# A change to a kernel

A Trainium2 kernel in raw Bass. Each change is traced through the code before it is run; then its result is given, and at the end why.

## The inputs

From the reference program:

~~~python
D_MODEL = 1024
BATCH = 1
SEQ = 512
DEPTH = 1
EXPAND = 2
D_MIX = EXPAND * D_MODEL
HEAD_DIM = 64
D_SSM = D_MIX // 2
D_ATT = D_MIX - D_SSM
H_SSM = D_SSM // HEAD_DIM
H_ATT = D_ATT // HEAD_DIM
SSM_GROUPS = 2
SSM_HPG = H_SSM // SSM_GROUPS
D_STATE = 128
CONV_K = 4
CONV_DIM = D_SSM + 2 * SSM_GROUPS * D_STATE
SSD_CHUNK = 128
DT_MIN = 0.001
DT_MAX = 0.1
ATT_BLOCK = 128
N_EXPERT_GROUPS = 4
EXPERTS_PER_GROUP = 8
N_EXPERTS = N_EXPERT_GROUPS * EXPERTS_PER_GROUP
D_EXPERT = D_MODEL // 4
TOP_K_IN_GROUP = 2
EPS = 1e-6
OFF_Z = 0
OFF_XBC = OFF_Z + D_SSM
OFF_DT = OFF_XBC + CONV_DIM
OFF_Q = OFF_DT + H_SSM
OFF_K = OFF_Q + D_ATT
OFF_V = OFF_K + D_ATT
OFF_F = OFF_V + D_ATT
IN_COLS = OFF_F + H_ATT
kernel_name = "hybrid_ssd_fox_hmoe"
_drawn_inputs = setup_inputs
def setup_inputs(seed: int = 0) -> dict:
    key = jax.random.key(seed)
    ks = jax.random.split(key, 24)
    f32 = jnp.float32
    nrm = lambda k, shp, sc: (jax.random.normal(k, shp, f32) * sc).astype(f32)
    gain = lambda k, shp: 1.0 + 0.05 * jax.random.normal(k, shp, f32)
    dt0 = jnp.exp(jax.random.uniform(ks[5], (DEPTH, H_SSM), f32, np.log(DT_MIN), np.log(DT_MAX)))
    return {
        "x": jax.random.normal(ks[0], (BATCH, SEQ, D_MODEL), f32),
        "norm_mix_w": gain(ks[1], (DEPTH, D_MODEL)),
        "w_in": nrm(ks[2], (DEPTH, D_MODEL, IN_COLS), D_MODEL ** -0.5),
        "conv_w": nrm(ks[3], (DEPTH, CONV_K, CONV_DIM), CONV_K ** -0.5),
        "conv_b": nrm(ks[4], (DEPTH, CONV_DIM), 0.01),
        "dt_bias": dt0 + jnp.log(-jnp.expm1(-dt0)),
        "a_log": jnp.log(jax.random.uniform(ks[6], (DEPTH, H_SSM), f32, 1.0, 16.0)),
        "d_skip": gain(ks[7], (DEPTH, H_SSM)),
        "ssm_norm_w": gain(ks[8], (DEPTH, D_SSM)),
        "q_norm_w": gain(ks[9], (DEPTH, HEAD_DIM)),
        "k_norm_w": gain(ks[10], (DEPTH, HEAD_DIM)),
        "fox_f_bias": 3.0 + 0.5 * jax.random.normal(ks[11], (DEPTH, H_ATT), f32),
        "att_out_norm_w": gain(ks[12], (DEPTH, D_ATT)),
        "w_out": nrm(ks[13], (DEPTH, D_MIX, D_MODEL), D_MIX ** -0.5),
        "norm_ffn_w": gain(ks[14], (DEPTH, D_MODEL)),
        "w_router_group": nrm(ks[15], (DEPTH, D_MODEL, N_EXPERT_GROUPS), D_MODEL ** -0.5),
        "b_router_group": nrm(ks[16], (DEPTH, N_EXPERT_GROUPS), 0.01),
        "w_router_expert": nrm(ks[17], (DEPTH, D_MODEL, N_EXPERTS), D_MODEL ** -0.5),
        "b_router_expert": nrm(ks[18], (DEPTH, N_EXPERTS), 0.01),
        "w_expert_gate": nrm(ks[19], (DEPTH, N_EXPERTS, D_MODEL, D_EXPERT), D_MODEL ** -0.5),
        "w_expert_up": nrm(ks[20], (DEPTH, N_EXPERTS, D_MODEL, D_EXPERT), D_MODEL ** -0.5),
        "w_expert_down": nrm(ks[21], (DEPTH, N_EXPERTS, D_EXPERT, D_MODEL), D_EXPERT ** -0.5),
    }
def setup_inputs(seed=0):
    import zlib
    import numpy as np
    out = dict(_drawn_inputs(seed))
    spreads = {}
    factors = {'conv_b': 4.764, 'b_router_group': 7.827, 'b_router_expert': 6.448}
    for name, (base, spread) in spreads.items():
        noise = np.random.default_rng([zlib.crc32(name.encode()), seed]).standard_normal(out[name].shape)
        drawn = base * np.exp(spread * noise) if base else spread * noise
        out[name] = __import__('jax').numpy.asarray(drawn.astype(out[name].dtype))
    for name, factor in factors.items():
        out[name] = (out[name] * factor).astype(out[name].dtype)
    return out
~~~

## The kernel

This version passes the check below. Parts that the changes do not touch are left out, as marked.

~~~python
from contextlib import ExitStack
import concourse.bass as bass
from concourse import mybir
ALU = mybir.AluOpType
ACT = mybir.ActivationFunctionType
AX = mybir.AxisListType.X
F32 = mybir.dt.float32
F32R = mybir.dt.float32r
BF16 = mybir.dt.bfloat16
I32 = mybir.dt.int32
P = 128
D = 1024
T = 512
TC = T // P
KC = D // P
H = 16
HD = 64
# ... lines 18 to 25 left out
NG, NEG = 4, 8
NE = NG * NEG
DE = 256
EPS = 1e-6
MASKED = -1e30
CAP = 64
NPAIR = NE // 2
# ... lines 33 to 36 left out
BLK = 512
RAW = 6
HL = 10
# ... lines 40 to 43 left out
N_Z, N_XBC, N_QK, N_V, N_SO, N_AO, N_END = 0, 8, 20, 36, 44, 52, 60
# ... lines 45 to 50 left out
NSTEP = NU // 2
def attention_steps(n, k):
    first, end = ((max(0, i) * NSTEP + 53) // 54 for i in ((n - N_SO) * KC + k, (n - N_SO) * KC + k + 1))
    return range(min(first, NSTEP), min(end, NSTEP))
CV_MIX, CV_SSM, CV_ATT, CV_TAP, CV_CB, CV_Q, CV_K, CV_FFN, CV_N = 0, 8, 16, 24, 72, 84, 85, 86, 94
def hybrid_layer(nc, x, norm_mix_w, w_in, conv_w, conv_b, dt_bias, a_log, d_skip, ssm_norm_w, q_norm_w, k_norm_w,
# ... lines 57 to 60 left out
    slots_dram = nc.dram_tensor("slots", [T * NE, 4], I32).ap()
    slots_by_pos = slots_dram.rearrange("(s e) w -> s (e w)", e=NE)
    with ExitStack() as ctx:
# ... lines 64 to 75 left out
        def sem(name):
            if name not in sems:
                sems[name] = ctx.enter_context(nc.semaphore(name))
            return sems[name]
# ... lines 80 to 89 left out
        m.update(overlay("region_s", 51,
                         [("hTl", [P, KC, T], F32R), ("Btm", [P, TC, 256], F32), ("BC", [P, 4, T], F32),
                          ("up", [P, 2, T + 3], F32), ("acc", [P, 2, T], F32), ("xs", [P, 2, T], F32)],
                         [("pad_x", [P, 33 * 256], F32), ("xTl", [P, KC, T], F32R)],
                         [("pad_s", [P, 28 * 256], F32), ("dec", [P, 2, BLK], F32), ("M", [P, 2, BLK], F32), ("Xs", [P, DS], F32),
                          ("Hst", [P, DS], F32), ("y", [P, DS], F32), ("yo", [P, BLK], F32), ("cbs", [P, 256], F32)],
                         [("pad_y", [P, 16 * 256], F32), ("syTh", [P, KC, T], F32R), ("syTl", [P, KC, T], F32R)],
                         [("ayTl", [P, KC, T], F32R)],
                         [("gu2", [P, 2, 2, KC, DE], F32), ("dn2", [P, 2, 2, D], F32)]))
        m.update(overlay("region_t", 14,
                         [("sq", [P, BLK], F32), ("qn", [P, 2, BLK], F32), ("slot_init", [P, 512], I32),
                          ("wdtf", [P, KC, 32], F32), ("cb3", [P, TC, 96], BF16), ("vecs", [CV_N, P], F32)]
# ... lines 102 to 114 stand in the diff
        m.update(overlay("region_z", 16, [("zs", [P, TC, D], F32)], [("dn3", [P, 2, 2, D], F32)]))
        zs = m["zs"]
        ident, tri, stri, ones = (sb(n, [P, P]) for n in ("ident", "tri", "stri", "ones"))
        ident_b, mask_ssd, mask_att = (sb(n, [P, P], BF16) for n in ("ident_b", "mask_ssd", "mask_att"))
        hsel = sb("hsel", [96, 32], BF16)
        crow = sb("crow", [96, T], BF16)
# ... lines 121 to 125 left out
        rbias = sb("rbias", [P, NG + NE])
        sp, lf, cum, tot = (sb(n, [P, TC, 32]) for n in ("sp", "lf", "cum", "tot"))
# ... lines 128 to 132 left out
        fss, fln, rf = (sb(n, [P, 4]) for n in ("fss", "fln", "rf"))
        m.update(overlay("region_m", 1, [(n, [P, 16, 8], F32) for n in ("qss", "qr")], [(n, [P, NU], F32) for n in ("nmax", "rsum", "rinv")]))
        qss, qr, nmax, rsum, rinv = (m[n] for n in ("qss", "qr", "nmax", "rsum", "rinv"))
        iota = sb("iota", [P, CAP])
        tok = sb("tok", [P, TC])
        tok_off = sb("tok_off", [P, 2, TC])
        wpk = sb("wpk", [P, KC])
# ... lines 140 to 146 stand in the diff
        pay = sb("pay", [P, 2, TC, 4], I32)
        most = sb("most", [P, 1])
        most_i = sb("most_i", [P, 1], I32)
        slot_rows, slot_scale = m["slot_rows"], m["slot_scale"]
        slot = m["slot"]
        spare = sb("spare", [1, 1])
        ps = [ctx.enter_context(nc.psum_tensor(f"bank{i}", [P, 512], F32)) for i in range(8)]
        raw, wh, wl = m["raw"], m["wh"], m["wl"]
        xin, hTf, hTh, hTl, xTh, xTl = m["xin"], m["hTf"], m["hTh"], m["hTl"], m["xTh"], m["xTl"]
        dtfT = m["qn"][:, 0, 0:T // 2]
# ... lines 157 to 159 left out
        Pe, PT, yTf = m["Pe"], m["PT"], m["yTf"]
        ayTh, ayTl, ysq, ysum = m["ayTh"], m["ayTl"], m["ysq"], m["ysum"]
# ... lines 162 to 169 stand in the diff
            return ap.unsqueeze(len(ap.shape)).broadcast_to(list(shape))
        def slot_source(i):
# ... lines 172 to 180 left out
        def pass_read(eng, n):
            if n < N_XBC:
                eng.wait_ge(sem("z_silu"), n - N_Z + 1)
            elif n < N_QK:
                eng.wait_ge(sem("up_copied"), n - N_XBC + 1)
            elif n < N_V:
                eng.wait_ge(sem("qk_scaled"), n - N_QK + 1)
            elif n < N_SO:
                eng.wait_ge(sem("v_copied"), n - N_V + 1)
            else:
                eng.wait_ge(sem("residual_added"), n - N_SO + 1)
# ... lines 192 to 211 left out
        def chunk_banks(c):
            return (ps[2], ps[3]) if c % 2 == 0 else (ps[5], ps[6])
        def output_low(eng, k):
            low_part(eng, "yT", k, m["syTl"][:, k, :], yTf[:, k % 2, :], m["syTh"][:, k, :])
        def slots_after(n):
            b, j = divmod(n, 4)
            first = b * KC + HL
# ... lines 219 to 228 left out
        def t_read(eng, i):
            if i < T_X:
                eng.wait_ge(sem("x_mixed"), 2 * TC)
            elif i < T_QK:
                eng.wait_ge(sem("x_rows"), i - T_X + 1)
            elif i < T_SY:
                eng.wait_ge(sem("qkT_stored"), i - T_QK + 1)
            elif i < T_P:
                eng.wait_ge(sem("yT_scaled"), i - T_SY + 1)
            else:
                pt_stored(eng, i - T_P)
        def x2T_stored(eng, n):
            eng.wait_ge(sem("x2T_front"), n)
            eng.wait_ge(sem("x2T_back"), n)
        def pt_stored(eng, v):
            eng.wait_ge(sem("pt_stored_act" if v % 2 == 0 else "pt_stored_dve"), v // 2 + 1)
# ... lines 245 to 251 stand in the diff
            sp.dma_start(raw[:, i % RAW, :], slot_source(i)).then_inc(sem(f"raw_in{i % RAW}"), 16)
        def gate_up_in(eng, p, r4):
            if isinstance(p, int):
                if p < NPAIR - 1:
                    eng.wait_ge(sem(f"gu_in{p % NGU}"), 64 * (p // NGU + 1))
                return m[f"gu{p % NGU}"]
            b = r4 % 2
            eng.wait_ge(sem(f"gu_in{b}"), (p - b) * 32 + 64 * (len(range(b, NPAIR - 1, NGU)) + 1 - NPAIR // 2))
            return m[f"gu{b}"]
        def down_in(eng, p, r4):
            if isinstance(p, int):
                eng.wait_ge(sem(f"dn_in{p % NDN}"), 32 * (p // NDN + 1))
                return m[f"dn{p % NDN}"]
            b = r4 % 2
            eng.wait_ge(sem(f"dn_in{b}"), (p - b) * 16 + 32 * (len(range(b, NPAIR, NDN)) + 1 - NPAIR // 2))
            return m[f"dn{b}"]
        def load_gate_up(sp, p, b, wrap=False, parts=(0, 1, 2, 3)):
# ... lines 269 to 275 left out
        def load_last_gate_up(sp):
            p = NPAIR - 1
            for part in range(2):
                rows = slice(part * KC // 2, (part + 1) * KC // 2)
# ... lines 280 to 283 left out
        def load_down(sp, p, b, wrap=False):
            e = p % NPAIR if wrap else p
            for half in range(2):
                src = w_expert_down[0][bass.ds(e + half * NPAIR, 1)].rearrange("e (p k) n -> p (e k n)", p=P)
                sp.dma_start(m[f"dn{b}"][:, half, :, :].rearrange("p k n -> p (k n)"), src).then_inc(sem(f"dn_in{b}"), 16)
# ... lines 289 to 295 stand in the diff
        block = ctx.enter_context(nc.Block())
        @block.sync
        def _(sp):
# ... lines 299 to 317 left out
            def load_router():
                sp.dma_start(rbias[:, 0:NG], b_router_group[0].partition_broadcast(P)).then_inc(sem("small_in"), 16)
# ... lines 320 to 344 left out
            sp.dma_start(zs[:, :, :], x.rearrange("(c p) d -> p c d", p=P)).then_inc(sem("residual_in"), 16)
# ... lines 346 to 354 left out
            for c in range(TC):
                sp.wait_ge(sem("residual_added"), 12 + c + 1)
# ... lines 357 to 362 stand in the diff
            sp.wait_ge(sem("x2_out"), 16 * TC)
            sp.wait_ge(sem("out_stored"), 16 * TC)
            sp.wait_ge(sem("f_squared"), TC)
            sp.wait_ge(sem("x2_transposed"), 2 * TC)
# ... lines 367 to 369 left out
            for p in range(4, NPAIR + 1):
# ... lines 371 to 377 left out
                elif p < NPAIR:
# ... lines 379 to 385 stand in the diff
                    for b in range(2):
# ... lines 387 to 396 left out
        def _(pool):
            count = [0]
            def step():
                count[0] += 1
                return count[0]
# ... lines 402 to 482 left out
            def sum_squares(hp):
                pool.wait_ge(sem("ay_squared"), hp + 1)
                if hp:
                    pool.wait_ge(sem("ay_summed"), hp)
                    pool.tensor_tensor(ysum[:], ysum[:], ysq[:], ALU.add).then_inc(sem("ay_summed"), 1)
# ... lines 488 to 490 left out
            pool.tensor_tensor(wr[:], wr[:], over(cvec[:, CV_FFN:CV_FFN + KC], P, KC, NG + NE), ALU.mult).then_inc(sem("wr_scaled"), 1)
# ... lines 492 to 501 left out
            lows(KC * 13 + HL, NSLOT)
            pool.wait_ge(sem("f_rstd"), TC)
            for k in range(2):
# ... lines 505 to 514 stand in the diff
                pool.wait_ge(sem("slots_cleared"), 16)
                pool.wait_ge(sem("payload_ready"), 1)
                for k in range(2):
                    for c in range(TC):
                        pool.indirect_dma_start(
                            out=slots_dram[:, :], out_offset=bass.IndirectOffsetOnAxis(ap=dest_i[:, k, c:c + 1], axis=0),
                            in_=pay[:, k, c, :], in_offset=None).then_inc(sem("slots_moved"), 16)
                pool.wait_ge(sem("slots_moved"), 16 * (2 * TC))
            def held(n):
                pool.wait_ge(sem("pool_seq"), n + count[0])
                pool.tensor_tensor(spare[0:1, 0:1], ones[0:1, 0:1], ones[0:1, 0:1], ALU.mult).then_inc(sem("pool_seq"), 1)
            def gather(p):
# ... lines 527 to 529 left out
                pool.indirect_dma_start(out=m["xg"][:, j, :], out_offset=None, in_=x2_dram[:, :],
                                        in_offset=bass.IndirectOffsetOnAxis(ap=slot_rows[:, p:p + 1], axis=0),
                                        bounds_check=T - 1, oob_is_err=False).then_inc(sem(f"xg_in{j}"), 16)
# ... lines 533 to 558 left out
            def scatter_more(p, r4, n):
# ... lines 560 to 564 left out
                pool.indirect_dma_start(out=out[:, :], out_offset=bass.IndirectOffsetOnAxis(ap=slot[:, r4, 1:2], axis=0),
                                        in_=m["yrow"][:, j, :], in_offset=None, bounds_check=T - 1, oob_is_err=False,
                                        compute_op=ALU.add).then_inc(sem(f"rows_out{j}"), 16)
# ... lines 568 to 573 left out
            for p in range(NPAIR):
                if p + 4 < NPAIR:
                    gather(p + 4)
# ... lines 577 to 583 stand in the diff
                        for j in range(2):
                            gather_more(it * 4 + (r4 + j), r4 + j, it * 12 + (3 * r4 + 2 * j - 3 * NPAIR), (it // (NPAIR // 4)) * CAP)
# ... lines 586 to 590 left out
        def _(act):
# ... lines 592 to 597 left out
            def high(i):
# ... lines 599 to 601 left out
                act.activation(wh[:, i % HL, :], raw[:, i % RAW, :], ACT.Copy).then_inc(sem("w_high"), 1)
# ... lines 603 to 653 left out
            def silu_x(f):
                act.wait_ge(sem("conv_done"), f + 1)
                if f < 8:
                    if f >= 2:
                        act.wait_ge(sem("x_transposed"), f - 1)
                    dst = xs[:, f % 2, :]
                else:
                    dst = BC[:, f - 8, :]
# ... lines 662 to 685 left out
            def qk_store(i):
                act.wait_ge(sem("qk_transposed"), i + 1)
                b, c = (i // 4) % 2, i % 4
                dst = (qT if i < 8 else kT)[:, 4 * b:4 * b + 4, c * P:(c + 1) * P]
# ... lines 690 to 729 left out
            def p_exp(v):
# ... lines 731 to 734 left out
                act.activation(Pe[:, v % 3, 0:n], ps[4 + v % 3][:, 0:n], ACT.Exp, bias=nmax[:, v:v + 1],
                               accum_out=rsum[:, v:v + 1]).then_inc(sem("p_exp"), 1)
# ... lines 737 to 790 left out
            def x2T_store(c):
                act.wait_ge(sem("x2_transposed"), 2 * c + 1)
                if c >= 2:
                    act.wait_ge(sem("logits_done"), c - 1)
                act.activation(x2T[:, c % 2, 0:4, :].rearrange("p k t -> p (k t)"), chunk_banks(c)[0][:], ACT.Copy)\
# ... lines 796 to 802 stand in the diff
                    x2T_store(c)
            act.wait_ge(sem("router_exponents"), 1)
            act.activation(gex[:], gex[:], ACT.Exp).then_inc(sem("router_exps"), 1)
            act.wait_ge(sem("router_exponents"), 2)
            act.activation(e2, e2, ACT.Exp).then_inc(sem("router_exps"), 1)
# ... lines 808 to 819 left out
            def rows_scale(p, j, gates):
# ... lines 821 to 823 left out
                act.activation(m["yrow"][:, j, 0:BLK], ps[6][:], ACT.Copy, scale=gates).then_inc(sem("y_scaled_act"), 1)
# ... lines 825 to 829 left out
            act.wait_ge(sem("scales_in_slots"), 1)
# ... lines 831 to 842 left out
        def _(pe):
# ... lines 844 to 913 left out
            def small_sums():
                pe.wait_ge(sem("dtf_copied"), 2)
                for c in range(TC):
                    at = slice(c // 2 * HD, c // 2 * HD + 32)
# ... lines 918 to 920 left out
            def small_cums():
# ... lines 922 to 924 left out
                flat = lf[:].rearrange("p c h -> p (c h)")
# ... lines 926 to 955 left out
            def seg(c, w):
# ... lines 957 to 959 left out
                for h in range(4 * w, 4 * w + 4):
                    dst = ps[5 + w % 2][:, (h % 4) * P:(h % 4 + 1) * P]
# ... lines 962 to 964 left out
            def diag(c, w):
# ... lines 966 to 972 left out
                for h in range(4 * w, 4 * w + 4):
                    at = (h % 8) * HD
# ... lines 975 to 1105 left out
            def x2_transpose(c):
                pe.wait_ge(sem("residual_added"), 12 + c + 1)
                if c >= 2:
                    x2T_stored(pe, c - 1)
                for k in range(KC):
                    last = pe.transpose(chunk_banks(c)[k // 4][:, k % 4 * P:(k % 4 + 1) * P], zs[:, c, k * P:(k + 1) * P], ident[:])
                    if k % 4 == 3:
# ... lines 1113 to 1133 stand in the diff
                        last = pe.matmul(ps[4][:, c:c + 1], ysum[:, c * P:(c + 1) * P], ones[:, 0:1], start=True, stop=True)
# ... lines 1135 to 1155 stand in the diff
                pe.wait_ge(sem(f"xg_in{j}"), (p - j) * 8 + 16)
                if not isinstance(p, int) or p >= 1:
# ... lines 1158 to 1185 left out
            def down(p, r4):
# ... lines 1187 to 1192 left out
                for nb in range(2):
                    for q in range(2):
                        for half in range(2):
                            r = slice(half * CAP, (half + 1) * CAP)
                            at = q * P + half * CAP
# ... lines 1198 to 1219 left out
        def _(dve):
            count = [0]
            def step():
                count[0] += 1
                return count[0]
            dve.memset(eps[:], EPS).then_inc(sem("eps_set"), 1)
            dve.wait_ge(sem("eps_set"), 1)
            dve.memset(up[:, :, 0:3], 0.0).then_inc(sem("dve_seq"), 1)
            dve.wait_ge(sem("dve_seq"), step())
# ... lines 1229 to 1240 left out
            dve.tensor_copy(cvec[:, 0:KC], ps[7][:, 0:KC]).then_inc(sem("dve_seq"), 1)
            dve.wait_ge(sem("dve_seq"), step())
# ... lines 1243 to 1278 left out
            for half in range(2):
                at = slice(half * HD, half * HD + 32)
                dve.tensor_copy(dtfT[at, :], ps[5][at, 0:T // 2]).then_inc(sem("dtf_copied"), 1)
            dve.wait_ge(sem("cvec_done"), 2)
            dve.tensor_copy(cvec[:, KC:], ps[4][:, KC:CV_N]).then_inc(sem("dve_seq"), 1)
            dve.wait_ge(sem("dve_seq"), step())
            dve.scalar_tensor_tensor(out=qkw[:], in0=cvec[:, CV_Q:CV_Q + 1], scalar=HD ** -0.5, in1=cvec[:, CV_K:CV_K + 1],
                                     op0=ALU.mult, op1=ALU.mult).then_inc(sem("dve_seq"), 1)
            dve.wait_ge(sem("dve_seq"), step())
# ... lines 1288 to 1291 left out
                                  brow[:].unsqueeze(1).broadcast_to([P, 2, 32]), ALU.add).then_inc(sem("dve_seq"), 1)
                last = step()
            dve.wait_ge(sem("dve_seq"), last)
            dve.tensor_scalar(u[:, :, H:], u[:, :, H:], -1.0, None, ALU.mult).then_inc(sem("dve_seq"), 1)
            dve.wait_ge(sem("dve_seq"), step())
# ... lines 1297 to 1302 left out
            dve.reciprocal(rw[:], w1[:]).then_inc(sem("dve_seq"), 1)
            dve.wait_ge(sem("dve_seq"), step())
            dve.scalar_tensor_tensor(out=cor[:], in0=w1[:], scalar=-1.0, in1=ew[:], op0=ALU.add, op1=ALU.subtract)\
                .then_inc(sem("dve_seq"), 1)
            dve.wait_ge(sem("dve_seq"), step())
            dve.tensor_tensor(cor[:], cor[:], rw[:], ALU.mult).then_inc(sem("dve_seq"), 1)
            dve.wait_ge(sem("dve_seq"), step())
            dve.wait_ge(sem("dt_acts"), 3)
            dve.tensor_tensor(sp[:], ab[:], cor[:], ALU.subtract).then_inc(sem("dve_seq"), 1)
            dve.wait_ge(sem("dve_seq"), step())
            dve.scalar_tensor_tensor(out=sp[:], in0=u[:], scalar=0.0, in1=sp[:], op0=ALU.max, op1=ALU.add)\
                .then_inc(sem("dve_seq"), 1)
            dve.wait_ge(sem("dve_seq"), step())
# ... lines 1316 to 1318 left out
                .then_inc(sem("dve_seq"), 1)
            dve.wait_ge(sem("dve_seq"), step())
# ... lines 1321 to 1325 left out
            dve.tensor_copy(cum[:], ps[7][:, 0:P].rearrange("p (c h) -> p c h", c=TC)).then_inc(sem("dve_seq"), 1)
            dve.wait_ge(sem("dve_seq"), step())
            dve.tensor_copy(tot[:], ps[7][:, P:2 * P].rearrange("p (c h) -> p c h", c=TC)).then_inc(sem("dve_seq"), 1)
            dve.wait_ge(sem("dve_seq"), step())
            for c in range(TC - 1):
                dve.tensor_tensor(cum[:, c + 1:, H:], cum[:, c + 1:, H:],
                                  tot[:, c:c + 1, H:].broadcast_to([P, TC - 1 - c, H]), ALU.add).then_inc(sem("dve_seq"), 1)
                dve.wait_ge(sem("dve_seq"), step())
            dve.tensor_scalar(cum[:, :, H:], cum[:, :, H:], -1.0, None, ALU.mult).then_inc(sem("dve_seq"), 1)
            dve.wait_ge(sem("dve_seq"), step())
            dve.tensor_scalar(ncum[:], cum[:, :, 0:H], -1.0, None, ALU.mult).then_inc(sem("dve_seq"), 1)
            dve.wait_ge(sem("dve_seq"), step())
            dve.tensor_tensor(res[:, :, 0:H], tot[:, :, 0:H], cum[:, :, 0:H], ALU.subtract).then_inc(sem("ends_known"), 1)
            dve.wait_ge(sem("ends_known"), 1)
            dve.tensor_copy(cb3[:, :, 0:32], cum[:]).then_inc(sem("dve_seq"), 1)
            dve.wait_ge(sem("dve_seq"), step())
            dve.tensor_tensor(u[:], cum[:], cb3[:, :, 0:32], ALU.subtract).then_inc(sem("dve_seq"), 1)
            dve.wait_ge(sem("dve_seq"), step())
            dve.tensor_copy(cb3[:, :, 32:64], u[:]).then_inc(sem("dve_seq"), 1)
            dve.wait_ge(sem("dve_seq"), step())
            dve.tensor_tensor(u[:], u[:], cb3[:, :, 32:64], ALU.subtract).then_inc(sem("dve_seq"), 1)
            dve.wait_ge(sem("dve_seq"), step())
# ... lines 1348 to 1352 left out
            def conv(f):
# ... lines 1354 to 1359 left out
                    .then_inc(sem("dve_seq"), 1)
                dve.wait_ge(sem("dve_seq"), step())
                for t in (2, 1, 0):
                    ins = dve.scalar_tensor_tensor(out=a, in0=up[:, f % 2, t:t + T], scalar=tap[t], in1=a, op0=ALU.mult, op1=ALU.add)
                    if t:
                        ins.then_inc(sem("dve_seq"), 1)
                        dve.wait_ge(sem("dve_seq"), step())
                ins.then_inc(sem("conv_done"), 1)
            def x_rows(f):
                dve.wait_ge(sem("x_transposed"), f + 1)
                dst = X[:, :, f * P:(f + 1) * P] if f < 8 else Btm[:, :, (f - 8) * P:(f - 7) * P]
# ... lines 1371 to 1423 left out
                        .then_inc(sem("dve_seq"), 1)
                    dve.wait_ge(sem("dve_seq"), step())
# ... lines 1426 to 1455 left out
            def add_residual(i):
                n = N_SO + i
                dve.wait_ge(sem("pass_done"), n + 1)
                r = rs_s if i < 8 else rs_a
                dst = zs[:, i % 4, (i // 4 % 2) * BLK:(i // 4 % 2 + 1) * BLK]
                dve.scalar_tensor_tensor(out=dst, in0=ps[n % 2][:], scalar=r[:, i % 4:i % 4 + 1], in1=dst, op0=ALU.mult, op1=ALU.add)\
                    .then_inc(sem("residual_added"), 1)
# ... lines 1463 to 1469 left out
                dve.reciprocal(rinv[:, pair], rsum[:, pair]).then_inc(sem("dve_seq"), 1)
                dve.wait_ge(sem("dve_seq"), step())
# ... lines 1472 to 1499 left out
            for n in range(N_SO, N_AO):
# ... lines 1501 to 1518 left out
                add_residual(n - N_SO)
            dve.wait_ge(sem("ya_rstd"), 1)
            dve.wait_ge(sem("small_in"), 16 * 7)
# ... lines 1522 to 1621 stand in the diff
            def tokens_copy(p, j):
# ... lines 1623 to 1625 left out
                dve.tensor_tensor(m["xgT"][:, j, 4:8, :], ps[3][:].rearrange("p (k t) -> p k t", k=4), over(wpk[:, 4:8], P, 4, P), ALU.mult)\
# ... lines 1627 to 1638 left out
            def rows_scale(p, j, gates):
# ... lines 1640 to 1642 left out
                dve.tensor_scalar(m["yrow"][:, j, BLK:], ps[7][:], gates, None, ALU.mult).then_inc(sem("y_scaled_dve"), 1)
# ... lines 1644 to 1679 left out
~~~

## The check

Each version is built for the chip and then run in the instruction-level simulator with its race detector on. The run must end, and the outputs must be finite and agree with the reference within bounds. A version can fail by a data race, a semaphore race, a deadlock, NaN or inf, wrong values, a read of memory that it has not written, or a refusal by the build. The simulator fills memory that was never written with NaN and refuses most reads of bytes that still belong to an earlier tile.

## Change 1, to the kernel above

~~~diff
--- before.py
+++ after.py
@@ -102,13 +102,11 @@
                          + [(n, [P, TC, 32], F32) for n in ("u", "ab", "ew", "w1", "rw", "cor", "res")],
                          [("Pe", [P, 3, T], F32), ("PT", [P, 2, T], F32), ("yTf", [P, 2, T], F32)],
                          [("pad_p", [P, 5, T], F32), ("ysq", [P, T], F32), ("ysum", [P, T], F32)],
-                         [("pad_f", [P, 5, T], F32), ("x_squares", [P, D], F32)],
-                         [("x2T", [P, 2, KC, P], F32), ("lg", [P, TC, NG + NE], F32)],
-                         [("pick", [P, 2 * TC, CAP], F32), ("vals", [P, 2 * TC, 3, NE], F32), ("gsel", [P, TC, NG, NEG], F32)],
-                         [("pad_r", [P, 5, T], F32), ("E12", [P, 2, TC, NE], F32), ("t12", [P, 2, TC, NE], F32),
-                          ("occ", [P, TC, NE], F32)]
-                         + [(n, [P, TC, NEG], F32) for n in ("sel", "sel2", "oh", "t8")]
-                         + [("per_token", [P, 11, TC], F32), ("goh", [P, TC, NG], F32), ("gex", [P, TC, NG], F32)],
+                         [("x2T", [P, 2, KC, P], F32), ("lg", [P, TC, NG + NE], F32), ("pick_tok01", [P, 2, 2, CAP], F32)],
+                         [("pick_tok23", [P, 2, 2, CAP], F32), ("pad_k", [P, 256], F32), ("pick", [P, 2 * TC, CAP], F32),
+                          ("vals", [P, 2 * TC, 2, NE], F32)],
+                         [("pad_r", [P, 5, T], F32), ("per_token", [P, 11, TC], F32), ("goh", [P, TC, NG], F32), ("gex", [P, TC, NG], F32),
+                          ("desc", [P, NE], F32), ("E12", [P, 2, TC, NE], F32), ("t12", [P, 2, TC, NE], F32), ("occ", [P, TC, NE], F32)],
                          [("sg", [P, DE], F32), ("hid", [P, DE], F32), ("hidT", [P, 2, DE], F32), ("yrow", [P, 2, D], F32),
                           ("slot_rows", [P, NPAIR], I32), ("slot_scale", [P, 2, NPAIR], F32), ("slot", [P, 4, 4], I32)],
                          ))
@@ -140,7 +138,7 @@
         wr = sb("wr", [P, KC, NG + NE])
         x2T, pick, vals = m["x2T"], m["pick"], m["vals"]
         inv, gi, gm, zg, pg, m1, i1, m2, i2, e2, e21 = (m["per_token"][:, i, :] for i in range(11))
-        goh, gex = m["goh"], m["gex"]
+        goh, gex, desc = m["goh"], m["gex"], m["desc"]
         eid = sb("eid", [P, 2, TC])
         place = sb("place", [P, 2, TC])
         dest_i = sb("dest_i", [P, 2, TC], I32)
@@ -162,8 +160,7 @@
         V = X
         wdtf, cb3, vecs, u, ab, ew, w1, rw, cor, res = (
             m[n] for n in ("wdtf", "cb3", "vecs", "u", "ab", "ew", "w1", "rw", "cor", "res"))
-        lg, gsel, sel, sel2, oh, t8 = (m[n] for n in ("lg", "gsel", "sel", "sel2", "oh", "t8"))
-        E12, t12, occ = (m[n] for n in ("E12", "t12", "occ"))
+        lg, E12, t12, occ = (m[n] for n in ("lg", "E12", "t12", "occ"))
         def heads(ap, n=HD):
             return ap.rearrange("p (h d) -> p h d", d=n)
         def over(ap, *shape):
@@ -245,7 +242,14 @@
         def tbank(i):
             return ps[2 + i % 2]
         def logit_bank(c):
-            return ps[(4, 7, 0, 1)[c]]
+            return ps[0 if c == 2 else 4]
+        def rank_columns(c):
+            return ps[6][:, 0:NE] if c == TC - 1 else ps[7][:, c * NE:(c + 1) * NE]
+        def pick_tok(c):
+            return m["pick_tok01" if c < 2 else "pick_tok23"][:, c % 2]
+        def square_sink(c):
+            first = HL - 2 if c == TC - 1 else 0
+            return wl[:, first:first + 2, :].rearrange("p s d -> p (s d)")
         def load_weight_slot(sp, i):
             if i >= RAW:
                 low_made(sp, "w", i - RAW)
@@ -289,7 +293,7 @@
         def more_experts(eng, expert):
             eng.wait_ge(sem("most_known"), 1)
             over_cap = eng.value_load(most_i[0:1, 0:1])
-            with eng.If(over_cap > CAP):
+            with eng.If(over_cap > 0):
                 with eng.Fori(NPAIR // 4, ROUNDS * NPAIR // 4) as it:
                     for r in range(4):
                         expert(it * 4 + r, r)
@@ -357,6 +361,7 @@
                 sp.dma_start(x2_dram[c * P:(c + 1) * P, :], zs[:, c, :]).then_inc(sem("x2_out"), 16)
                 sp.dma_start(out[c * P:(c + 1) * P, :], zs[:, c, :]).then_inc(sem("out_stored"), 16)
             sp.wait_ge(sem("pass_done"), N_END)
+            sp.wait_ge(sem("f_squared"), TC - 1)
             load_gate_up(sp, 1, 1)
             sp.wait_ge(sem("xg_in0"), 16)
             load_gate_up(sp, 2, 2, parts=(0, 1))
@@ -379,7 +384,7 @@
                     load_last_gate_up(sp)
             sp.wait_ge(sem("most_known"), 1)
             over_cap = sp.value_load(most_i[0:1, 0:1])
-            with sp.If(over_cap > CAP):
+            with sp.If(over_cap > 0):
                 sp.wait_ge(sem("gate_up_done"), NPAIR)
                 sp.wait_ge(sem("down_done"), NPAIR)
                 with sp.Fori(NPAIR // 2, ROUNDS * NPAIR // 2) as it:
@@ -505,10 +510,8 @@
                 pool.tensor_copy(pay[:, k, :, 3].bitcast(F32), rf[:]).then_inc(sem("pool_seq"), 1)
                 pool.wait_ge(sem("pool_seq"), step())
             flat12 = E12[:].rearrange("p k c e -> p (k c) e")
-            pool.wait_ge(sem("occupied"), 1)
-            pool.tensor_tensor(vals[:, :, 0, :], flat12, over(tok_off[:].rearrange("p k c -> p (k c)"), P, 2 * TC, NE), ALU.mult)\
-                .then_inc(sem("vals_pool"), 1)
-            pool.tensor_tensor(vals[:, :, 2, :], flat12, over(pay[:, :, :, 3].bitcast(F32).rearrange("p k c -> p (k c)"), P, 2 * TC, NE),
+            pool.wait_ge(sem("occupied"), TC)
+            pool.tensor_tensor(vals[:, :, 1, :], flat12, over(pay[:, :, :, 3].bitcast(F32).rearrange("p k c -> p (k c)"), P, 2 * TC, NE),
                                ALU.mult).then_inc(sem("vals_pool"), 1)
             pool.wait_ge(sem("x2_out"), 16 * TC)
             def slots_to_dram():
@@ -577,7 +580,7 @@
                 scatter(p)
             pool.wait_ge(sem("most_known"), 1)
             over_cap = pool.value_load(most_i[0:1, 0:1])
-            with pool.If(over_cap > CAP):
+            with pool.If(over_cap > 0):
                 slots_to_dram()
                 with pool.Fori(NPAIR // 4, ROUNDS * NPAIR // 4) as it:
                     for r4 in (0, 2):
@@ -796,7 +799,9 @@
                     .then_inc(sem("x2T_front"), 1)
             for c in range(TC):
                 act.wait_ge(sem("residual_added"), 12 + c + 1)
-                act.activation(m["x_squares"][:], zs[:, c, :], ACT.Square, accum_out=fss[:, c:c + 1]).then_inc(sem("f_squared"), 1)
+                if c == TC - 1:
+                    x2T_store(c)
+                act.activation(square_sink(c), zs[:, c, :], ACT.Square, accum_out=fss[:, c:c + 1]).then_inc(sem("f_squared"), 1)
                 act.wait_ge(sem("f_squared"), c + 1)
                 rstd(fss[:, c:c + 1], fln[:, c:c + 1], rf[:, c:c + 1], "f", D)
                 if c < TC - 1:
@@ -1113,21 +1118,45 @@
                         last.then_inc(sem("x2_transposed"), 1)
             def router(c):
                 pe.wait_ge(sem("x2T_front"), c + 1)
+                if c % 2:
+                    pe.wait_ge(sem("occupied"), c // 2 + 1)
                 for k in range(KC):
                     if k == KC // 2:
                         pe.wait_ge(sem("x2T_back"), c + 1)
                     last = pe.matmul(logit_bank(c)[:, 0:NG + NE], x2T[:, c % 2, k, :], wr[:, k, :],
                                      start=(k == 0), stop=(k == KC - 1))
                 last.then_inc(sem("logits_done"), 1)
+            def ranks(c):
+                pe.wait_ge(sem("occupied"), c + 1)
+                if 0 < c < TC - 1:
+                    pe.wait_ge(sem("placed"), c)
+                last = pe.matmul(rank_columns(c), stri[:], occ[:, c, :], start=(c == 0), stop=True, skip_group_check=True)
+                for later in range(c + 1, TC - 1):
+                    last = pe.matmul(rank_columns(later), ones[:], occ[:, c, :], start=(c == 0), stop=False, skip_group_check=True)
+                last.then_inc(sem("ranks_done"), 1)
+            def last_rank_from(c):
+                pe.matmul(rank_columns(TC - 1), ones[:], occ[:, c, :], start=(c == 0), stop=False, skip_group_check=True)
+            def slot_tokens(c):
+                pe.wait_ge(sem("picked"), c + 1)
+                for k in range(2):
+                    for half in range(2):
+                        last = pe.matmul(ps[5][half * CAP:(half + 1) * CAP, 0:NPAIR], pick_tok(c)[:, k, :],
+                                         E12[:, k, c, half * NPAIR:(half + 1) * NPAIR], start=(c == 0 and k == 0), stop=(c == TC - 1 and k == 1))
+                return last
             for n in range(N_AO, N_END):
+                c = n - N_END + TC - 1
                 for k in range(KC):
                     pass_tile(n, k)
-                    if n > N_END - TC and k == KC // 2 - 1:
-                        x2_transpose(n - N_END + TC - 1)
-                if n == N_END - TC + 1:
-                    pe.wait_ge(sem("wr_scaled"), 1)
-                if n > N_END - TC:
-                    router(n - N_END + TC - 1)
+                    if c >= 0 and k == 1:
+                        x2_transpose(c)
+                    if c >= 0 and k == 5:
+                        if c == 0:
+                            pe.wait_ge(sem("wr_scaled"), 1)
+                        router(c)
+                    if c == 2 and k == 6:
+                        ranks(1)
+                if c == 1:
+                    ranks(0)
                 if n == N_AO:
                     pe.wait_ge(sem("ay_summed"), NHP)
                     for c in range(TC):
@@ -1135,21 +1164,23 @@
                     last.then_inc(sem("ay_sums"), 1)
             x2_transpose(TC - 1)
             router(TC - 1)
-            pe.wait_ge(sem("occupied"), 1)
-            flat = occ[:].rearrange("p c e -> p (c e)")
-            last = pe.matmul(ps[7][:, 0:P], stri[:], flat, start=True, stop=True)
-            for c in range(1, TC):
-                last = pe.matmul(ps[7][:, c * NE:P], ones[:], flat[:, 0:P - c * NE], start=False, stop=True,
-                                 skip_group_check=True)
+            last_rank_from(0)
+            last_rank_from(1)
+            ranks(2)
+            last_rank_from(2)
+            slot_tokens(0)
+            slot_tokens(1)
+            ranks(3)
+            slot_tokens(2)
+            slot_tokens(3).then_inc(sem("slots_done"), 1)
+            for c in range(TC):
+                last = pe.matmul(ps[6][:, 2 * NE:3 * NE], ones[:], occ[:, c, :], start=(c == 0), stop=(c == TC - 1))
             last.then_inc(sem("ranks_done"), 1)
-            for c in range(TC):
-                last = pe.matmul(ps[6][:, 0:NE], ones[:], occ[:, c, :], start=(c == 0), stop=(c == TC - 1))
-            last.then_inc(sem("ranks_done"), 1)
-            pe.wait_ge(sem("picked"), 1)
-            pe.wait_ge(sem("vals_pool"), 2)
+            pe.wait_ge(sem("vals_dve"), 1)
+            pe.wait_ge(sem("vals_pool"), 1)
             for i in range(2 * TC):
                 for half in range(2):
-                    last = pe.matmul(ps[5][half * CAP:(half + 1) * CAP, 0:3 * NPAIR].rearrange("p (w e) -> p w e", w=3), pick[:, i, :],
+                    last = pe.matmul(ps[0][half * CAP:(half + 1) * CAP, 0:2 * NPAIR].rearrange("p (w e) -> p w e", w=2), pick[:, i, :],
                                      vals[:, i, :, half * NPAIR:(half + 1) * NPAIR], start=(i == 0), stop=(i == 2 * TC - 1))
             last.then_inc(sem("slots_done"), 1)
             def tokens_transpose(p, j):
@@ -1522,100 +1553,103 @@
             def x2T_store(c):
                 if c >= 2:
                     dve.wait_ge(sem("logits_done"), c - 1)
-                if c == TC - 1:
-                    dve.wait_ge(sem("x2_transposed"), 2 * c + 1)
-                    dve.tensor_copy(x2T[:, c % 2, 0:4, :].rearrange("p k t -> p (k t)"), chunk_banks(c)[0][:]).then_inc(sem("x2T_front"), 1)
                 dve.wait_ge(sem("x2_transposed"), 2 * c + 2)
                 dve.tensor_copy(x2T[:, c % 2, 4:8, :].rearrange("p k t -> p (k t)"), chunk_banks(c)[1][:]).then_inc(sem("x2T_back"), 1)
-            def logits(c):
+            def done(ins):
+                ins.then_inc(sem("dve_seq"), 1)
+                dve.wait_ge(sem("dve_seq"), step())
+            def first_max(vals, top, at, key, n):
+                done(dve.tensor_reduce(top, vals, AX, ALU.max))
+                done(dve.scalar_tensor_tensor(out=key, in0=vals, scalar=top, in1=desc[:, 0:n], op0=ALU.is_ge, op1=ALU.mult))
+                done(dve.tensor_reduce(at, key, AX, ALU.max))
+            def route_group(c):
+                at = slice(c, c + 1)
                 dve.wait_ge(sem("logits_done"), c + 1)
                 dve.wait_ge(sem("f_rstd"), c + 1)
-                dve.scalar_tensor_tensor(out=lg[:, c, :], in0=logit_bank(c)[:, 0:NG + NE], scalar=rf[:, c:c + 1],
-                                         in1=rbias[:], op0=ALU.mult, op1=ALU.add).then_inc(sem("dve_seq"), 1)
-                step()
-            for i in range(8, 16):
-                if i >= 13:
-                    x2T_store(i - 13)
+                done(dve.scalar_tensor_tensor(out=lg[:, c, :], in0=logit_bank(c)[:, 0:NG + NE], scalar=rf[:, at],
+                                              in1=rbias[:], op0=ALU.mult, op1=ALU.add))
+                first_max(lg[:, c, 0:NG], gm[:, at], gi[:, at], goh[:, c, :], NG)
+                done(dve.tensor_scalar(goh[:, c, :], desc[:, 0:NG], gi[:, at], MASKED, ALU.not_equal, ALU.mult))
+                done(dve.tensor_tensor(t12[:, 0, c, :].rearrange("p (g e) -> p g e", g=NG), lg[:, c, NG:].rearrange("p (g e) -> p g e", g=NG),
+                                       over(goh[:, c, :], P, NG, NEG), ALU.add))
+            def route_first(c):
+                at = slice(c, c + 1)
+                first_max(t12[:, 0, c, :], m1[:, at], i1[:, at], t12[:, 1, c, :], NE)
+                done(dve.tensor_scalar(E12[:, 0, c, :], desc[:], i1[:, at], None, ALU.is_equal))
+            def route_second(c):
+                at = slice(c, c + 1)
+                done(dve.scalar_tensor_tensor(out=t12[:, 0, c, :], in0=E12[:, 0, c, :], scalar=MASKED, in1=t12[:, 0, c, :],
+                                              op0=ALU.mult, op1=ALU.add))
+                first_max(t12[:, 0, c, :], m2[:, at], i2[:, at], t12[:, 1, c, :], NE)
+                done(dve.tensor_scalar(E12[:, 1, c, :], desc[:], i2[:, at], None, ALU.is_equal))
+                dve.tensor_tensor(occ[:, c, :], E12[:, 0, c, :], E12[:, 1, c, :], ALU.add).then_inc(sem("occupied"), 1)
+            def places(c):
+                dve.wait_ge(sem("ranks_done"), c + 1)
+                dve.tensor_tensor(t12[:, :, c, :], E12[:, :, c, :], over_heads(rank_columns(c)), ALU.mult).then_inc(sem("placed"), 1)
+                dve.wait_ge(sem("placed"), c + 1)
+                done(dve.tensor_reduce(place[:, :, c], t12[:, :, c, :], AX, ALU.add))
+            def over_heads(ap):
+                return ap.unsqueeze(1).broadcast_to([P, 2, NE])
+            def pick_tokens(c):
+                for k in range(2):
+                    last = dve.tensor_scalar(pick_tok(c)[:, k, :], iota[:], place[:, k, c:c + 1], tok_off[:, 0, c:c + 1], ALU.is_equal, ALU.mult)
+                last.then_inc(sem("picked"), 1)
+            done(dve.tensor_scalar(desc[:], iota[:, 0:NE], -1.0, float(NE), ALU.mult, ALU.add))
+            for i in range(8, 13):
                 add_residual(i)
                 lows_after(N_SO + i)
-            for c in range(TC - 1):
-                logits(c)
-            x2T_store(TC - 1)
-            logits(TC - 1)
-            dve.wait_ge(sem("dve_seq"), count[0])
-            def first_max(vals, top, at, tmp, n):
-                dve.tensor_reduce(top, vals, AX, ALU.max).then_inc(sem("dve_seq"), 1)
-                dve.wait_ge(sem("dve_seq"), step())
-                dve.tensor_tensor(tmp, vals, over(top, P, TC, n), ALU.is_lt).then_inc(sem("dve_seq"), 1)
-                dve.wait_ge(sem("dve_seq"), step())
-                dve.scalar_tensor_tensor(out=tmp, in0=tmp, scalar=float(NE), in1=iota[:, 0:n].unsqueeze(1).broadcast_to([P, TC, n]),
-                                         op0=ALU.mult, op1=ALU.add).then_inc(sem("dve_seq"), 1)
-                dve.wait_ge(sem("dve_seq"), step())
-                dve.tensor_reduce(at, tmp, AX, ALU.min).then_inc(sem("dve_seq"), 1)
-                dve.wait_ge(sem("dve_seq"), step())
-            def one_hot(dst, at, n):
-                dve.tensor_tensor(dst, iota[:, 0:n].unsqueeze(1).broadcast_to([P, TC, n]), over(at, P, TC, n), ALU.is_equal)\
-                    .then_inc(sem("dve_seq"), 1)
-                dve.wait_ge(sem("dve_seq"), step())
-            groups = lg[:, :, 0:NG]
-            first_max(groups, gm, gi, goh[:], NG)
-            dve.tensor_tensor(gex[:], groups, over(gm, P, TC, NG), ALU.subtract).then_inc(sem("router_exponents"), 1)
-            dve.wait_ge(sem("router_exponents"), 1)
-            one_hot(goh[:], gi, NG)
-            dve.tensor_tensor(gsel[:], lg[:, :, NG:].rearrange("p c (g e) -> p c g e", g=NG), over(goh[:], P, TC, NG, NEG), ALU.mult)\
-                .then_inc(sem("dve_seq"), 1)
-            dve.wait_ge(sem("dve_seq"), step())
-            dve.tensor_reduce(sel[:], gsel[:].rearrange("p c g e -> p c e g"), AX, ALU.add).then_inc(sem("dve_seq"), 1)
-            dve.wait_ge(sem("dve_seq"), step())
-            first_max(sel[:], m1, i1, t8[:], NEG)
-            one_hot(oh[:], i1, NEG)
-            dve.scalar_tensor_tensor(out=sel2[:], in0=oh[:], scalar=MASKED, in1=sel[:], op0=ALU.mult, op1=ALU.add)\
-                .then_inc(sem("dve_seq"), 1)
-            dve.wait_ge(sem("dve_seq"), step())
-            first_max(sel2[:], m2, i2, t8[:], NEG)
+            x2T_store(0)
+            route_group(0)
+            add_residual(13)
+            route_first(0)
+            route_second(0)
+            x2T_store(1)
+            route_group(1)
+            add_residual(14)
+            route_first(1)
+            x2T_store(2)
+            route_second(1)
+            places(0)
+            pick_tokens(0)
+            route_group(2)
+            places(1)
+            add_residual(15)
+            route_first(2)
+            pick_tokens(1)
+            x2T_store(3)
+            route_second(2)
+            route_group(3)
+            route_first(3)
+            route_second(3)
+            places(2)
+            pick_tokens(2)
+            places(3)
+            pick_tokens(3)
+            dve.tensor_tensor(gex[:], lg[:, :, 0:NG], over(gm, P, TC, NG), ALU.subtract).then_inc(sem("router_exponents"), 1)
             dve.tensor_tensor(e2, m2, m1, ALU.subtract).then_inc(sem("router_exponents"), 1)
-            for k, at in ((0, i1), (1, i2)):
-                dve.scalar_tensor_tensor(out=eid[:, k, :], in0=gi, scalar=float(NEG), in1=at, op0=ALU.mult, op1=ALU.add)\
-                    .then_inc(sem("dve_seq"), 1)
-                last = step()
-            dve.wait_ge(sem("dve_seq"), last)
-            dve.tensor_tensor(E12[:].rearrange("p k c e -> p (k c) e"), iota[:, 0:NE].unsqueeze(1).broadcast_to([P, 2 * TC, NE]),
-                              over(eid[:].rearrange("p k c -> p (k c)"), P, 2 * TC, NE), ALU.is_equal).then_inc(sem("dve_seq"), 1)
-            dve.wait_ge(sem("dve_seq"), step())
-            dve.tensor_tensor(occ[:], E12[:, 0], E12[:, 1], ALU.add).then_inc(sem("occupied"), 1)
-            dve.wait_ge(sem("router_exps"), 1)
-            dve.tensor_reduce(zg, gex[:], AX, ALU.add).then_inc(sem("dve_seq"), 1)
-            dve.wait_ge(sem("dve_seq"), step())
-            dve.reciprocal(pg, zg).then_inc(sem("dve_seq"), 1)
-            dve.wait_ge(sem("router_exps"), 2)
-            dve.tensor_scalar(e21, e2, 1.0, None, ALU.add).then_inc(sem("dve_seq"), 1)
-            step()
-            dve.wait_ge(sem("dve_seq"), step())
-            dve.reciprocal(inv, e21).then_inc(sem("dve_seq"), 1)
-            dve.wait_ge(sem("dve_seq"), step())
-            gates = pay[:, :, :, 2].bitcast(F32)
-            dve.tensor_tensor(gates[:, 0, :], inv, pg, ALU.mult).then_inc(sem("dve_seq"), 1)
-            dve.wait_ge(sem("dve_seq"), step())
-            dve.tensor_tensor(gates[:, 1, :], e2, gates[:, 0, :], ALU.mult).then_inc(sem("dve_seq"), 1)
-            dve.wait_ge(sem("dve_seq"), step())
-            dve.tensor_tensor(vals[:, :, 1, :], E12[:].rearrange("p k c e -> p (k c) e"), over(gates.rearrange("p k c -> p (k c)"), P, 2 * TC, NE),
-                              ALU.mult).then_inc(sem("dve_seq"), 1)
-            dve.wait_ge(sem("dve_seq"), step())
-            dve.wait_ge(sem("ranks_done"), 1)
-            dve.tensor_tensor(t12[:], E12[:], ps[7][:, 0:P].rearrange("p (c e) -> p c e", c=TC).unsqueeze(1)
-                              .broadcast_to([P, 2, TC, NE]), ALU.mult).then_inc(sem("dve_seq"), 1)
-            dve.wait_ge(sem("dve_seq"), step())
-            dve.tensor_reduce(place[:], t12[:], AX, ALU.add).then_inc(sem("dve_seq"), 1)
-            dve.wait_ge(sem("dve_seq"), step())
-            dve.tensor_tensor(pick[:], iota[:].unsqueeze(1).broadcast_to([P, 2 * TC, CAP]),
-                              over(place[:].rearrange("p k c -> p (k c)"), P, 2 * TC, CAP), ALU.is_equal).then_inc(sem("picked"), 1)
+            done(dve.tensor_tensor(pick[:], iota[:].unsqueeze(1).broadcast_to([P, 2 * TC, CAP]),
+                                   over(place[:].rearrange("p k c -> p (k c)"), P, 2 * TC, CAP), ALU.is_equal))
             dve.wait_ge(sem("slots_done"), 1)
             dve.tensor_scalar(slot_rows[:], ps[5][:, 0:NPAIR], float(NO_ROW), None, ALU.add).then_inc(sem("rows_known"), 1)
-            dve.tensor_copy(slot_scale[:].rearrange("p w e -> p (w e)"), ps[5][:, NPAIR:3 * NPAIR]).then_inc(sem("scales_in_slots"), 1)
+            for k, at in ((0, i1), (1, i2)):
+                dve.tensor_scalar(eid[:, k, :], at, -1.0, float(NE), ALU.mult, ALU.add).then_inc(sem("dve_seq"), 1)
+                step()
+            dve.wait_ge(sem("router_exps"), 2)
+            done(dve.tensor_reduce(zg, gex[:], AX, ALU.add))
+            done(dve.reciprocal(pg, zg))
+            done(dve.tensor_scalar(e21, e2, 1.0, None, ALU.add))
+            done(dve.reciprocal(inv, e21))
+            gates = pay[:, :, :, 2].bitcast(F32)
+            done(dve.tensor_tensor(gates[:, 0, :], inv, pg, ALU.mult))
+            done(dve.tensor_tensor(gates[:, 1, :], e2, gates[:, 0, :], ALU.mult))
+            dve.tensor_tensor(vals[:, :, 0, :], E12[:].rearrange("p k c e -> p (k c) e"), over(gates.rearrange("p k c -> p (k c)"), P, 2 * TC, NE),
+                              ALU.mult).then_inc(sem("vals_dve"), 1)
+            dve.wait_ge(sem("slots_done"), 2)
+            dve.tensor_copy(slot_scale[:].rearrange("p w e -> p (w e)"), ps[0][:, 0:2 * NPAIR]).then_inc(sem("scales_in_slots"), 1)
             dve.scalar_tensor_tensor(out=dest_i[:], in0=place[:], scalar=float(NE), in1=eid[:], op0=ALU.mult, op1=ALU.add)\
                 .then_inc(sem("payload_ready"), 1)
-            dve.wait_ge(sem("ranks_done"), 2)
-            dve.tensor_reduce(most[:], ps[6][:, 0:NE], AX, ALU.max).then_inc(sem("dve_seq"), 1)
+            dve.wait_ge(sem("ranks_done"), TC + 1)
+            dve.tensor_reduce(most[:], ps[6][:, 2 * NE:3 * NE], AX, ALU.max).then_inc(sem("dve_seq"), 1)
             dve.wait_ge(sem("dve_seq"), step())
             dve.tensor_copy(most_i[:], most[:]).then_inc(sem("most_known"), 1)
             dve.wait_ge(sem("scales_in_slots"), 1)
~~~

### Trace

1. Hunks in order.
 - region_t: `x_squares`, `gsel` and the `sel` family go; `pick_tok01`, `pick_tok23`, `pad_k` and `desc` come; `vals` shrinks to two words.
 - Aliases follow.
 - `logit_bank` becomes ps4/ps0. `rank_columns` gives ps7 columns for c = 0..2 and ps6 for c = 3. `square_sink` uses wl slots 0-1 or 8-9.
 - Three visible `If`s change from `> CAP` to `> 0`.
 - SP waits `f_squared` 3 before gate/up pair 1.
 - Pool waits `occupied` 4 and writes one `vals` word.
 - ACT moves the last x2T front copy to itself.
 - PE interleaves transposes, routers, ranks and slot matmuls.
 - DVE routes per chunk, with `placed`, `picked` and `vals_dve`.

2. Do the region_t aliases collide? In bytes: x2T 0-8192, lg to 8768, pick_tok01 to 9792; pick_tok23 0-1024, pick 2048-4096, vals 4096-6144; per_token 10240-10416, goh and gex to 10560, desc to 10688, E12 to 11712, t12 to 12736, occ to 13248. The last is below 14336. pick_tok23, pick and vals lie over x2T. Their DVE writes follow `route_group(3)`, which waits `logits_done` 4, so all router reads are over. Pool's write waits `occupied` 4, behind the same point.

3. slot_rows at 12288-12352 and slot_scale to 12480 lie over t12. DVE's t12 reads end in `places(3)`, each with a `done`. yrow 4096-12288 covers vals and E12, but slot scales follow `slots_done` 2, after the last PE read. desc lies over ysq; its write follows `ya_rstd` 1. PE's read of ysum waits `ay_summed`, and the left-out ACT part presumably consumes `ay_sums`; that line is not printed, and the old residual-phase order rests on the same wait.

4. Is `square_sink` writing live weights? Weight blocks hold 8 slots per four passes. Passes 56..59 use slot numbers 112..119, wl indices 2..9. Chunks 0..2 write wl 0-1, last used by block 13; ACT waits `residual_added` 13, meaning pass 56 has ended. Chunk 3 writes wl 8-9 after `residual_added` 16, meaning pass 59 has ended. Two 512-column slots make 1024 elements, equal to D. SP's wait `f_squared` 3 orders the first three against gu1; whether gu1 reaches wl 8-9 rests on left-out layout lines. No finding follows from them.

5. Are dropped `lows_after` calls missed? For n = 57..59, b = 14 and first = 112 + 10 = 122, above the 120 slots of 15 blocks. They would make nothing.

6. Does the interleaving deadlock? In pass 57, PE transposes chunk 0 at k = 1 needing `residual_added` 13, already given by DVE's residual 12. Router 0 at k = 5 needs both copies; ACT and DVE make them. DVE then takes logits 1 and residual 13. In pass 58, transpose 1 needs 14 and router 1 needs `occupied` 1, which DVE gives before `x2T_store(1)`'s successor. In pass 59, transpose 2 needs 15, given by residual 14 before `route_second(1)`; `ranks(1)` needs `occupied` 2 and `placed` 1, and DVE reaches `places(0)` with `ranks_done` 1 already set. At the end, transpose 3 needs 16, router 3 `occupied` 2, `ranks(2)` `occupied` 3 and `placed` 2, then `slot_tokens(0)` `picked` 1. DVE's order supplies each without waiting on a later PE item. No cycle.

7. Banks: router 2 writes ps0, used by pass 58. Transpose 2 had waited `residual_added` 15, so DVE's read of pass 58 is finished. ps4 for router 1 waits `occupied` 1 and for router 3 `occupied` 2, each after the previous DVE logit read. ps6 for the last ranks follows both x2T copies of chunk 3. `ranks(1)` waits `placed` 1 and `ranks(2)` waits `placed` 2, so DVE's ps7 reads never overlap PE writes.

8. Are first-max semantics preserved? desc holds 32 minus index; `is_ge` times desc then max picks the lowest index at the top. Groups other than the chosen get -1e30, and the first expert gets it too for the second search. eid = 32 - i1 is the global expert. These are correct.

9. Do the ps7 rank groups accumulate? The old code wrote all 128 columns with one `start=True` and then only `start=False`. The new one writes `start=(c == 0)` on every matmul of `ranks(0)`:
 - stri on occ0 into columns 0-31, start True;
 - `later` = 1: ones on occ0 into columns 32-63, start True, stop False;
 - `later` = 2: ones on occ0 into columns 64-95, start True, stop False.
 The Trainium skill's page on PSUM (Partial Sum Buffer) states that a starting matmul clears the written-bits of its entire 2 KiB bank over the quadrants written, leaving data alone. All three outputs cover 128 partitions of ps7. The third therefore clears the bits of columns 32-63, which hold chunk 0's expert counts.

10. Does anything set those bits again before use? Between `ranks(0)` and `ranks(1)` PE writes ps0, ps1, ps2, ps3, but not ps7. DVE reads of ps7 set nothing. Then `ranks(1)` issues stri on occ1 into columns 32-63 with start False. The bit is clear, so it overwrites instead of adding: chunk 1's ranks lose all chunk 0 counts. `skip_group_check=True` disables a group check and supplies no accumulation. Columns 64-95 keep their bits, as the last start was theirs, so chunk 2 sums correctly.

11. The ps6 group: `last_rank_from(0)` starts, the other three accumulate, and the totals start in columns 64-95 only after chunk 3's sum is complete; its data survives. ps5's two halves are in different quadrants, so their starts do not interfere. The fault is confined to chunk 1.

12. Consequence: `places(1)` yields ranks beginning at 0 for each expert, the same as chunk 0's. With about 8 assignments per expert and chunk, nearly every chunk 1 assignment shares a slot with chunk 0. `slot_tokens` then sums two `tok_off` values in one slot, and gates and row scales add as well. The row becomes a wrong or out-of-range index; the gather's `bounds_check` with `oob_is_err=False` can skip it. Many expert outputs vanish or land on wrong tokens.

13. Do the `> 0` branches repair it? They always run now. `dest_i` uses the same place, so colliding records overwrite each other in slots_dram; the rounds cover further positions, not lost ones. Whether each engine's loop counts fit is in left-out lines, though the shown conditions agree.

14. Ranking: the cleared bits are certain on every schedule, since PE writes land in issue order and all waits pass. A bad row index might surface as an access fault instead, but the visible bounds check favours finite wrong expert sums. The forecast is wrong values.

Verdict before the run: it gives wrong values (chance of passing: 10 in 100).

### Result

The version failed with a data race.

~~~text
RaceCondition: Single-core race (core 0)
WRITE(slots) without proper synchronization with prior op WRITE(slots) that updates slots_moved to 16, but this WRITE only waited on slots_moved >= 0. Both are SDMA packets (numbered per (queue, engine) ring, over the whole run, in the order their producers registered them): prior is packet #33 on SWDGE queue 0 (qPoolDynamic) engine 3; current is packet #34 on SWDGE queue 0 (qPoolDynamic) engine 0: different SDMA engines of one queue, and nothing but a waited semaphore orders packets across engines. Remedy: wait the earlier DMA's semaphore before issuing the later one, or keep every packet of  [cut]
Prior Instruction I-896 :  PL DMACopy out=[dt.int32@slots_set:[[4, 16384], [1, 4]]] in=[dt.int32@s_pay_set:[[32, 128], [1, 4]], dt.int32@s_dest_i_set:[[8, 128], [1, 1]], R[Pool_last_index_894]] queue=qPoolDynamic mode=Copy oob_is_err=True cce_op=AluOpType.bypass single_packet=False ant_dge_precooked=False  update:S[slots_moved]+=16
Current Instruction I-899 :  PL DMACopy out=[dt.int32@slots_set:[[4, 16384], [1, 4]]] in=[dt.int32@s_pay_set+4:[[32, 128], [1, 4]], dt.int32@s_dest_i_set+1:[[8, 128], [1, 1]], R[Pool_last_index_897]] queue=qPoolDynamic mode=Copy oob_is_err=True cce_op=AluOpType.bypass single_packet=False ant_dge_precooked=False  update:S[slots_moved]+=16
~~~

## Trying a fix

Steps 9, 10 and 13 found it: `start=(c == 0)` on the `later` matmuls costs chunk 1 its carried counts. I-896 and I-899 write `slots` rows through `dest_i` columns 0 and 1, which then share rows. Only the first matmul into ps7 may start the group.

~~~diff
--- before.py
+++ after.py
@@ -1133,5 +1133,5 @@
                 last = pe.matmul(rank_columns(c), stri[:], occ[:, c, :], start=(c == 0), stop=True, skip_group_check=True)
                 for later in range(c + 1, TC - 1):
-                    last = pe.matmul(rank_columns(later), ones[:], occ[:, c, :], start=(c == 0), stop=False, skip_group_check=True)
+                    last = pe.matmul(rank_columns(later), ones[:], occ[:, c, :], start=False, stop=False, skip_group_check=True)
                 last.then_inc(sem("ranks_done"), 1)
             def last_rank_from(c):
~~~

The stri matmul of `ranks(0)` clears the bank's bits once. The `later` matmuls then overwrite clear columns and set bits that stay set, so every expert's places run on across chunks and `dest_i` names each row once. Waits, counts and space stay as they were. The main risk is the branch under `over_cap > 0`: it always runs, and its loop rests partly on left-out lines that the race kept from running to the end. Chance of passing: 69 in 100.

The patched version passed the check.

The run confirms that the race on `slots` is gone, that outputs agree and that the always-taken `over_cap > 0` branch ends; the patched version was not run on a chip. The patch cures the fault by restoring the carried counts. It adds no wait and gives up no overlap or part of the change. The `start=(c == 0)` in `last_rank_from` is the first matmul of its ps6 group and needs no mending.

## Why change 1 failed

The rule that decides the case is from the Trainium skill's page on PSUM: a starting matmul clears the written-bits of its whole 2 KiB bank over the quadrants it writes, and a later matmul without `start` overwrites where the bit is clear.

Before the change, one starting matmul covered all 128 columns of ps7 and the rest only added, so no two assignments to one expert had the same rank, and each had its own row of `slots_dram`. A chip would be harmed too: ranks would be wrong, and duplicate rows would have no fixed winner (not run).

The trace in hindsight. Steps 9, 10 and 12 found the real cause, and the passing run of the patched version bears it out. The miss is in step 13, "colliding records overwrite each other in slots_dram", and in the ranking of step 14.

Step 13 did not ask whether the overwriting was ordered. The printed loop issues 2 × 4 = 8 `pool.indirect_dma_start` calls, each ending in `.then_inc(sem("slots_moved"), 16)`. The wait `pool.wait_ge(sem("slots_moved"), 16 * (2 * TC))` stands after all of them. Two calls naming one row are therefore two unordered writes. Step 13 had also noted that the branch now always runs, so the race is met before any comparison of outputs. Step 14 weighed an access fault against wrong values and did not weigh a race.

Step 3 closed the reuse of `ysum` with "presumably", which is not a closing line; no run shows a fault there.

To carry over. When an accumulation change makes computed scatter indices collide, check whether the DMAs that use those indices have a semaphore wait between them: if none does, a run with the race detector on can stop at the duplicate row before any output is compared. In one PSUM bank, let only the first matmul issued there carry `start` when several column groups stay open over the same 32-partition quadrants.
